# A change to a kernel

A Trainium2 kernel in Tile. Each change is traced through the code before it is run; then its result is given, and at the end why.

## The inputs

From the reference program:

~~~python
D_MODEL = 1024
BATCH = 1
SEQ = 1024
DEPTH = 1
GRID_W = 64
CTX_LEN = 256
D_MIX = D_MODEL
D_SGU = D_MIX // 2
SGU_HEADS = 4
SGU_HEAD_DIM = D_SGU // SGU_HEADS
CHUNK = 128
D_LRU = D_MIX - D_SGU
LRU_HEADS = 8
LRU_HEAD_DIM = D_LRU // LRU_HEADS
CONV_W = 4
CONV_PAD = (1, 2)
RG_C = 8.0
N_EXPERTS = 16
EC_FACTOR = 2
D_EXPERT = 2048
N_MOD = 6
D_IN = 2 * D_SGU + 2 * D_LRU
EPS = 1e-6
kernel_name = "hybrid_sgu_rglru_ecmoe_dit"
_drawn_inputs = setup_inputs
def setup_inputs(seed: int = 0) -> dict:
    key = jax.random.key(seed)
    ks = jax.random.split(key, 32)
    f32 = jnp.float32
    def nrm(k, shape, scale):
        return jax.random.normal(k, shape, f32) * scale
    a0 = jax.random.uniform(ks[20], (DEPTH, 2, D_LRU), f32, 0.9, 0.999)
    p = a0 ** (1.0 / RG_C)
    rg_lam = jnp.log(p) - jnp.log1p(-p)
    return {
        "x": nrm(ks[0], (BATCH, SEQ, D_MODEL), 1.0),
        "c": nrm(ks[1], (BATCH, D_MODEL), 1.0),
        "ctx": nrm(ks[2], (BATCH, CTX_LEN, D_MODEL), 1.0),
        "c_ctx": nrm(ks[3], (D_MODEL,), 1.0),
        "w_mod": nrm(ks[4], (DEPTH, D_MODEL, N_MOD * D_MODEL), 0.5 * D_MODEL ** -0.5),
        "b_mod": nrm(ks[5], (DEPTH, N_MOD * D_MODEL), 0.02),
        "norm1_g": 1.0 + nrm(ks[6], (DEPTH, D_MODEL), 0.02),
        "norm2_g": 1.0 + nrm(ks[7], (DEPTH, D_MODEL), 0.02),
        "w_in": nrm(ks[8], (DEPTH, D_MODEL, D_IN), D_MODEL ** -0.5),
        "sgu_g": 1.0 + nrm(ks[9], (DEPTH, D_SGU), 0.02),
        "sgu_w": nrm(ks[10], (DEPTH, SGU_HEADS, CHUNK, CHUNK), CHUNK ** -0.5),
        "sgu_b": 1.0 + nrm(ks[11], (DEPTH, SGU_HEADS, CHUNK), 0.02),
        "conv_w": nrm(ks[12], (DEPTH, CONV_W, D_LRU), CONV_W ** -0.5),
        "conv_b": nrm(ks[13], (DEPTH, D_LRU), 0.02),
        "rg_wa": nrm(ks[14], (DEPTH, 2, LRU_HEADS, LRU_HEAD_DIM, LRU_HEAD_DIM), LRU_HEAD_DIM ** -0.5),
        "rg_ba": nrm(ks[15], (DEPTH, 2, D_LRU), 0.02),
        "rg_wi": nrm(ks[16], (DEPTH, 2, LRU_HEADS, LRU_HEAD_DIM, LRU_HEAD_DIM), LRU_HEAD_DIM ** -0.5),
        "rg_bi": nrm(ks[17], (DEPTH, 2, D_LRU), 0.02),
        "rg_lam": rg_lam,
        "w_out": nrm(ks[18], (DEPTH, D_MIX, D_MODEL), D_MIX ** -0.5),
        "w_router": nrm(ks[19], (DEPTH, D_MODEL, N_EXPERTS), D_MODEL ** -0.5),
        "w1": nrm(ks[21], (DEPTH, N_EXPERTS, D_MODEL, D_EXPERT), D_MODEL ** -0.5),
        "w3": nrm(ks[22], (DEPTH, N_EXPERTS, D_MODEL, D_EXPERT), D_MODEL ** -0.5),
        "w2": nrm(ks[23], (DEPTH, N_EXPERTS, D_EXPERT, D_MODEL), D_EXPERT ** -0.5),
        "final_g": 1.0 + nrm(ks[24], (D_MODEL,), 0.02),
    }
def setup_inputs(seed=0):
    import zlib
    import numpy as np
    out = dict(_drawn_inputs(seed))
    spreads = {}
    factors = {'norm1_g': 4.958,
     'norm2_g': 8.0,
     'sgu_g': 8.0,
     'sgu_b': 8.0,
     'rg_ba': 8.0,
     'rg_bi': 8.0,
     'final_g': 2.839}
    for name, (base, spread) in spreads.items():
        noise = np.random.default_rng([zlib.crc32(name.encode()), seed]).standard_normal(out[name].shape)
        drawn = base * np.exp(spread * noise) if base else spread * noise
        out[name] = __import__('jax').numpy.asarray(drawn.astype(out[name].dtype))
    for name, factor in factors.items():
        out[name] = (out[name] * factor).astype(out[name].dtype)
    return out
~~~

## The kernel

This version passes the check below. Parts that the changes do not touch are left out, as marked.

~~~python
from contextlib import ExitStack
import concourse.bass as bass
import concourse.tile as tile
from concourse import mybir
from concourse._compat import with_exitstack
F32 = mybir.dt.float32
F32R = mybir.dt.float32r
BF = mybir.dt.bfloat16
I32 = mybir.dt.int32
AF = mybir.ActivationFunctionType
OP = mybir.AluOpType
AX = mybir.AxisListType
S = 1024
D = 1024
CTX = 256
NE = 16
FE = 2048
P = 128
CAP = 128
EPS = 1e-6
RAW = 12
LA = 2
class Two:
    def __init__(self, tiles, n):
        self.tiles, self.n = tiles, n
    def __getitem__(self, ix):
        i = ix[1]
        if isinstance(i, slice):
            h = i.start // self.n
            assert (i.stop - 1) // self.n == h
            i = slice(i.start - h * self.n, i.stop - h * self.n)
        else:
            h, i = divmod(i, self.n)
        return self.tiles[h][(ix[0], i) + tuple(ix[2:])]
@with_exitstack
def hybrid_layer(ctx, tc, x, c, ctxt, c_ctx, w_mod, b_mod, norm1_g, norm2_g, w_in, sgu_g, sgu_w,
                 sgu_b, conv_w, conv_b, rg_wa, rg_ba, rg_wi, rg_bi, rg_lam, w_out, w_router,
                 w1, w3, w2, final_g, out):
    nc = tc.nc
    V, A, PE, G = nc.vector, nc.scalar, nc.tensor, nc.gpsimd
    x = x[0]
    ctxt = ctxt[0]
    out = out[0]
    w_mod, w_in, w_out, w_router = w_mod[0], w_in[0], w_out[0], w_router[0]
    w1, w3, w2 = w1[0], w3[0], w2[0]
    con = ctx.enter_context(tc.tile_pool(name="con", bufs=1))
    rawp = ctx.enter_context(tc.tile_pool(name="raw", bufs=RAW))
    pss = ExitStack()
    psp = pss.enter_context(tc.tile_pool(name="ps", bufs=8, space=bass.MemoryType.PSUM))
    drp = ctx.enter_context(tc.tile_pool(name="dr", bufs=1, space=bass.MemoryType.DRAM))
    ctx.enter_context(tc.manual_schedule())
    x2d = drp.tile([S, D], F32, name="x2d")
    hx2d = drp.tile([S, D], F32, name="hx2d")
    banks = [psp, psp]
    def bank(shape, name, small=0):
        return banks[small].tile(shape, F32, name=name, tag="bk")
    def raw(shape, dt, name):
        return rawp.tile(shape, dt, name=name, tag="raw")
    def raw2(shape, dt, name):
        n = shape[1] // 2
# ... lines 61 to 66 stand in the diff
            q, h = divmod(u, 2)
            r = 4096 // w.shape[2]
            t = raw([P, 2048], F32, "raw")
# ... lines 70 to 75 stand in the diff
        plan(which, w, e)
        while pieces:
            load_next()
    def presplit(n, eng, pool=None):
        while nsplit[0] < min(len(units), n):
            s = units[nsplit[0]][1]
            hi = (pool or sp).tile([P, 2048], F32R, name="hi")
            lo = (pool or sp).tile([P, 2048], F32R, name="lo")
            A.activation(hi, s, AF.Copy)
            eng.tensor_tensor(lo, s, hi, op=OP.subtract)
            ready[nsplit[0]] = (hi, lo)
            nsplit[0] += 1
    def unit(key):
        n = nused[0]
        nused[0] += 1
        assert units[n][0] == key
        presplit(max(n + 1 + LA, min(n + 3 + LA, 8)), V)
        return ready.pop(n)
    plan("1", w1, 0)
    plan("3", w3, 0)
    ph1 = ExitStack()
    wbs, bps, p0s = ExitStack(), ExitStack(), ExitStack()
    edge = wbs.enter_context(tc.tile_pool(name="edge", bufs=1, side="right"))
    edge.tile([P, 56], F32, name="edge_pad")
    wb = wbs.enter_context(tc.tile_pool(name="wb", bufs=2, side="right"))
    bp = bps.enter_context(tc.tile_pool(name="bp", bufs=1, side="right"))
    p0 = p0s.enter_context(tc.tile_pool(name="p0", bufs=1, side="right"))
    prm = p0.tile([72, P], F32, name="prm")
    prm2 = p0.tile([56, P], F32, name="prm2")
    nc.sync.dma_start(prm[0:8], c.rearrange("o (k p) -> (o k) p", p=P))
    A.dma_start(prm[8:16], c_ctx.rearrange("(k p) -> k p", p=P))
    A.dma_start(prm[16:64], b_mod.rearrange("o (k p) -> (o k) p", p=P))
    A.dma_start(prm[64:72], norm1_g.rearrange("o (k p) -> (o k) p", p=P))
    wcols = [1024, 1280, 0, 256, 1536, 1792]
    wraw = {}
    def wblk(n):
        if n // 2 not in wraw:
            t = wb.tile([P, 8, 2 * P], F32, name="wraw")
            col = wcols[n // 2]
            nc.sync.dma_start(t, w_in[:, col:col + 2 * P].rearrange("(k p) f -> p k f", p=P))
            wraw[n // 2] = t
        return wraw[n // 2][:, :, (n % 2) * P:(n % 2 + 1) * P]
    wm0 = {}
    ctx_sb = p0.tile([P, 2, D], F32, name="ctx_sb")
    for k in range(8):
        wm0[k] = raw([P, 2048], F32, "wmod")
        nc.sync.dma_start(wm0[k], w_mod[k * P:(k + 1) * P, 0:2048])
        if k == 3:
            nc.sync.dma_start(ctx_sb, ctxt.rearrange("(t p) d -> p t d", p=P))
    wblk(0)
    xh = [raw2([P, 4, D], F32, "xh") for _ in range(2)]
    for q in range(4):
        nc.sync.dma_start(xh[q // 2][:, q % 2 * 2:q % 2 * 2 + 2],
                          x[q * 256:(q + 1) * 256].rearrange("(t p) d -> p t d", p=P))
    A.preload_act_table_set("natural_log_exp_and_others")
    jp = con.tile([P, P], I32, name="jp")
    G.iota(jp, pattern=[[1, P]], base=0, channel_multiplier=-1)
    ident = con.tile([P, P], F32, name="ident")
    V.tensor_scalar(ident, jp, 0.0, None, op0=OP.is_equal)
    iota_s = con.tile([P, P], F32, name="iota_s")
    G.iota(iota_s, pattern=[[1, P]], base=0, channel_multiplier=0,
           allow_small_or_imprecise_dtypes=True)
    tv = con.tile([P, 8, NE, 2], F32, name="tv")
    G.iota(tv[:, :, :, 0], pattern=[[P, 8], [0, NE]], base=0, channel_multiplier=1,
           allow_small_or_imprecise_dtypes=True)
    for r0, n_, src in ((72, 8, rg_lam.rearrange("o d (b p) -> (o d b) p", p=P)),
                        (80, 8, rg_ba.rearrange("o d (b p) -> (o d b) p", p=P)),
                        (88, 8, rg_bi.rearrange("o d (b p) -> (o d b) p", p=P)),
                        (96, 8, norm2_g.rearrange("o (k p) -> (o k) p", p=P)),
                        (104, 16, conv_w.rearrange("o j (b p) -> (o j b) p", p=P)),
                        (120, 4, conv_b.rearrange("o (b p) -> (o b) p", p=P)),
                        (124, 4, sgu_g.rearrange("o (b p) -> (o b) p", p=P))):
        G.dma_start(prm2[r0 - 72:r0 - 72 + n_], src)
# ... lines 149 to 156 stand in the diff
    pp = bank([P, P], "pp")
    PE.transpose(pp[:, :16], prm[:16], ident[:16, :16])
    V.tensor_copy(cc, pp[:, :16])
    def rstd(dst, ssq, m, n, gap=lambda: None):
        V.tensor_scalar(m, ssq, 1.0 / n, EPS, op0=OP.mult, op1=OP.add)
        A.activation(dst, m, AF.Ln)
        A.activation(dst, dst, AF.Exp, scale=-0.5)
        gap()
        V.tensor_mul(m, m, dst)
        gap()
        V.tensor_mul(m, m, dst)
        gap()
        V.tensor_scalar(m, m, -0.5, 1.5, op0=OP.mult, op1=OP.add)
        gap()
        V.tensor_mul(dst, dst, m)
    cs = con.tile([P, 8, 2], F32, name="cs")
    sc = p0.tile([P, 16], F32, name="sc")
    A.activation(sc, cc, AF.Exp, scale=-1.0)
    V.tensor_scalar(sc, sc, 1.0, None, op0=OP.add)
    V.reciprocal(sc, sc)
    V.tensor_mul(cs.rearrange("p k s -> p s k"), cc.rearrange("p (s k) -> p s k", s=2),
                 sc.rearrange("p (s k) -> p s k", s=2))
    cs4 = p0.tile([P, 8, 4], F32R, name="cs4")
    V.tensor_copy(cs4[:, :, 0:2], cs)
    V.tensor_sub(cs4[:, :, 2:4], cs, cs4[:, :, 0:2])
    mrow = p0.tile([4, 2048], F32, name="mrow")
    junk = p0.tile([P, D], F32, name="junk")
    def row_sq(v, o):
        A.activation(junk, v, AF.Square, accum_out=stat[:, 0, o:o + 1])
    def row_ln(o, n):
        G.tensor_scalar(stat[:, 1, o:o + n], stat[:, 0, o:o + n], 1.0 / D, EPS, op0=OP.mult, op1=OP.add)
        A.activation(stat[:, 2, o:o + n], stat[:, 1, o:o + n], AF.Ln)
        A.activation(stat[:, 2, o:o + n], stat[:, 2, o:o + n], AF.Exp, scale=-0.5)
    def row_nr(o, n):
        m, r = stat[:, 1, o:o + n], stat[:, 2, o:o + n]
        G.tensor_tensor(m, m, r, op=OP.mult)
        G.tensor_tensor(m, m, r, op=OP.mult)
        G.tensor_scalar(m, m, -0.5, 1.5, op0=OP.mult, op1=OP.add)
        G.tensor_tensor(r, r, m, op=OP.mult)
    def row_nrm(v, o):
        V.tensor_scalar(v, v, stat[:, 2, o:o + 1], None, op0=OP.mult)
    lam = prmT[:, 72:80]
    lt = p0.tile([P, 4, 8], F32, name="lt")
    c8 = con.tile([P, 2, 8], F32, name="c8")
    def lam_consts():
        V.tensor_scalar(lt[:, 0], lam, -1.0, None, op0=OP.mult)
        V.tensor_tensor(lt[:, 0], lt[:, 0], lam, op=OP.max)
        A.activation(lt[:, 1], lt[:, 0], AF.Exp, scale=-1.0)
        V.tensor_scalar(lt[:, 2], lt[:, 1], 2.0, None, op0=OP.add)
        V.reciprocal(lt[:, 2], lt[:, 2])
# ... lines 207 to 209 left out
        for n in (15, 13, 11, 9, 7, 5, 3, 1):
            G.tensor_tensor(lt[:, 3], lt[:, 3], lt[:, 2], op=OP.mult)
            G.tensor_scalar(lt[:, 3], lt[:, 3], 1.0 / n, None, op0=OP.add)
# ... lines 213 to 215 left out
        G.tensor_tensor(lt[:, 3], lt[:, 3], lt[:, 0], op=OP.add)
        G.tensor_scalar(c8[:, 0], lt[:, 3], 8.0, None, op0=OP.mult)
        G.tensor_scalar(c8[:, 1], lt[:, 3], -8.0, None, op0=OP.mult)
    def wsplit(n, eng=V):
# ... lines 220 to 222 left out
        A.activation(hi, t, AF.Copy)
        eng.tensor_tensor(lo, t, hi, op=OP.subtract)
        return hi, lo
    pm = [bank([4, 512], "pm") for _ in range(4)]
    ctr = []
    def ctx_t(kp):
        p = bank([P, 2, CTX], "tp")
        for j in range(2):
            k = 2 * kp + j
            for t in range(2):
                PE.transpose(p[:, j, t * P:(t + 1) * P], ctx_sb[:, t, k * P:(k + 1) * P], ident)
        ctr.append(p)
    for k in range(8):
        hi = p0.tile([P, 2048], F32R, name="mhi", bufs=2)
        lo = p0.tile([P, 2048], F32R, name="mlo", bufs=2)
        for c0, n_ in (((0, 4),) if k < 7 else ((0, 1), (1, 1), (2, 1), (3, 1))):
            sl = slice(c0 * 512, (c0 + n_) * 512)
            A.activation(hi[:, sl], wm0[k][:, sl], AF.Copy)
            V.tensor_sub(lo[:, sl], wm0[k][:, sl], hi[:, sl])
            for w in (hi, lo):
                for n in range(c0, c0 + n_):
                    PE.matmul(pm[n], cs4[:, k, :], w[:, n * 512:(n + 1) * 512],
                              start=(k == 0 and w is hi), stop=(k == 7 and w is lo))
        if k == 2:
            pp = bank([P, 72], "pp")
            PE.transpose(pp, prm, ident[:72, :72])
# ... lines 249 to 261 left out
    w_ = [wsplit(0), wsplit(1, G)]
    pt = bank([P, 16, 4], "pmt")
    for j in range(16):
        PE.transpose(pt[:, j], mrow[:, j * P:(j + 1) * P], ident[:4, :4])
    ctx_t(3)
    modc = con.tile([P, 16, 2], F32, name="modc")
    V.tensor_tensor(modc, pt[:, :, 0:2], prmT[:, 16:32].unsqueeze(2).to_broadcast([P, 16, 2]), op=OP.add)
    V.tensor_tensor(modc, pt[:, :, 2:4], modc, op=OP.add)
    A1 = con.tile([P, 8, 2], F32, name="A1")
    V.scalar_tensor_tensor(A1, modc[:, 8:16, :], 1.0,
                           prmT[:, 64:72].unsqueeze(2).to_broadcast([P, 8, 2]),
                           op0=OP.add, op1=OP.mult)
# ... lines 274 to 276 left out
    hcT = [raw([P, 8, CTX], F32R, n) for n in ("hch", "hcl")]
# ... lines 278 to 284 left out
    def modsplit(srcs, k, s, hi, lo):
# ... lines 286 to 288 left out
        for j, src in enumerate(srcs):
            d, sc_, sh_ = t[:, j * w:(j + 1) * w], A1[:, k + j, s:s + 1], sh1[:, k + j, s:s + 1]
            if n in (8, 9, 10, 11, 15, 19):
                A.activation(d, src, AF.Identity, bias=sh_, scale=sc_)
            else:
                V.tensor_scalar(d, src, sc_, sh_, op0=OP.mult, op1=OP.add)
        A.activation(hi, t, AF.Copy)
# ... lines 296 to 307 left out
    mcol = con.tile([P, 4, 8], F32, name="mcol")
    todo = [(g, k) for g in (0, 2, 1, 3) for k in range(8)]
    nload, ndone = [0], [0]
    def mod_load():
        n = nload[0]
        if n < len(todo):
            g, k = todo[n]
            nc.sync.dma_start(ring[:, n % 3], w_mod[k * P:(k + 1) * P, (2 + g) * D:(3 + g) * D])
            nload[0] += 1
    def mod_rows(cnt=1):
        for _ in range(cnt):
# ... lines 319 to 323 left out
            else:
                V.scalar_tensor_tensor(macc, row, cs[:, k, 0:1], macc, op0=OP.mult, op1=OP.add)
            ndone[0] += 1
            mod_load()
    def mod_cols():
        g = todo[ndone[0] - 1][0]
        p = bank([P, 8, 2], "pm")
        for j in range(8):
            PE.matmul(p[:, j], ring[:, 3, j * P:(j + 1) * P], ones, start=True, stop=True)
        V.tensor_tensor(mcol[:, g], p[:, :, 0], prmT[:, 32 + 8 * g:40 + 8 * g], op=OP.add)
    def xx_mm(b, part, w):
        p = bank([P, 512], "px")
        if part == 0:
            p = p[:, :CTX]
        cm_mm(p, w, (hcT, hxT.get(0), hxT.get(1))[part])
        XX[b, part] = p
    xp = [bank([P, 2, CTX], "px")]
    XX[0, 0], XX[1, 0] = xp[0][:, 0], xp[0][:, 1]
    for hf in range(2):
        hxT[hf] = (raw2([P, 8, 512], F32R, "hxh"), raw2([P, 8, 512], F32R, "hxl"))
    tsrc = {}
    def t_step(u):
# ... lines 346 to 349 left out
        tsrc[u] = bank([P, 512], "tp")
        for t in range(4):
            PE.transpose(tsrc[u][:, t * P:(t + 1) * P], xh[hf][:, t, k * P:(k + 1) * P], ident)
# ... lines 353 to 360 left out
    def x_step(u, n):
# ... lines 362 to 364 left out
        else:
            if k == 0:
                XX[n, 1 + hf] = bank([P, 512], "px")
            ks, act, p = (k,), hxT[hf], XX[n, 1 + hf]
        wh, wl = w_[n]
# ... lines 370 to 381 left out
    def lam_all():
        pp = bank([P, 56], "pp")
        PE.transpose(pp, prm2, ident[:56, :56])
# ... lines 385 to 389 left out
    after = {1: lambda: (sq(2), sq(3), nrm(0, 1)), 2: lambda: ln(2, 2), 3: lambda: nrm(2, 3),
             4: lambda: sq(4), 5: lambda: sq(5), 6: lambda: sq(6), 7: lambda: (sq(7), ln(4, 4)),
             8: lambda: nrm(4), 9: lambda: (nrm(5), lam_all()), 10: lambda: nrm(6), 11: lambda: nrm(7)}
# ... lines 393 to 398 left out
    for u in range(20):
        t_step(u)
        m_step(u)
        after.get(u, lambda: None)()
# ... lines 403 to 409 left out
    uT = pu.tile([P, 4, S], F32, name="uT")
    hs = raw2([P, 4, S], F32, "hs")
# ... lines 412 to 417 left out
    XB = CTX + S
    gwr = {}
    def load_gw(b):
        t = gp.tile([P, 2, 2, 64], F32, name="gwr", bufs=2)
        for ty, src in enumerate((rg_wa, rg_wi)):
# ... lines 423 to 425 left out
    def conv(b, part):
# ... lines 427 to 436 left out
        A.activation(dst, p, AF.Identity, bias=prmT[:, 120 + b:121 + b], scale=cw(1))
        V.scalar_tensor_tensor(d3[:, :, 1:], p3[:, :, :w - 1], cw(0), d3[:, :, 1:],
                               op0=OP.mult, op1=OP.add)
        V.scalar_tensor_tensor(d3[:, :, :w - 1], p3[:, :, 1:], cw(2), d3[:, :, :w - 1],
                               op0=OP.mult, op1=OP.add)
        V.scalar_tensor_tensor(d3[:, :, :w - 2], p3[:, :, 2:], cw(3), d3[:, :, :w - 2],
                               op0=OP.mult, op1=OP.add)
    XS = {}
    def xb_split(b):
# ... lines 446 to 448 left out
        A.activation(xbh, xb, AF.Copy)
        V.tensor_sub(xbl, xb, xbh)
        XS[b] = (xbh, xbl)
    def gw_split(b):
        gr_ = gwr.pop(b)
        for hh in range(2):
            pr_ = slice(hh * 64, (hh + 1) * 64)
            s_ = gr_[pr_].rearrange("p a c j -> p (a c) j")
            A.activation(gwh[pr_, :, pr_], s_, AF.Copy)
            V.tensor_sub(gwl[pr_, :, pr_], s_, gwh[pr_, :, pr_])
    def gates_a(b):
        xb = XBT.pop(b)
        xbh, xbl = XS.pop(b)
# ... lines 462 to 468 left out
        for ty, dst, pc in ((1, i, 88), (0, r, 80)):
            for dr in range(2):
                bias = prmT[:, pc + 4 * dr + b:pc + 4 * dr + b + 1]
                for s0, n in ((0, CTX), (CTX, 512), (CTX + 512, 512)):
                    p = bank([P, 512], "pg")[:, :n]
                    mm(p, ty * 2 + dr, s0, n)
                    d0 = s0 if dr == 0 else (S if s0 == 0 else s0 - CTX)
                    A.activation(dst[:, dr, d0:d0 + n], p, AF.Sigmoid, bias=bias)
        G.tensor_tensor(i[:, 0], i[:, 0], xb, op=OP.mult)
        G.tensor_tensor(i[:, 1, :S], i[:, 1, :S], xb[:, CTX:], op=OP.mult)
        G.tensor_tensor(i[:, 1, S:], i[:, 1, S:], xb[:, :CTX], op=OP.mult)
        for dr in range(2):
            j = 4 * dr + b
            A.activation(t[:, dr], r[:, dr], AF.Tanh, scale=c8[:, 1, j:j + 1])
        for dr in range(2):
            j = 4 * dr + b
            q = bp.tile([P, XB], F32, name="gq", tag="bh")
            A.activation(r[:, dr], r[:, dr], AF.Exp, scale=c8[:, 0, j:j + 1])
            V.tensor_mul(q, r[:, dr], r[:, dr])
            V.scalar_tensor_tensor(t[:, dr], q, 1.0, t[:, dr], op0=OP.add, op1=OP.mult)
        GS[b] = (r, i, t)
    def gates_sqrt(b):
# ... lines 491 to 493 left out
        A.activation(t[:, 0], t[:, 0], AF.Sqrt)
        if b < 3:
            xb_split(b + 1)
        A.activation(t[:, 1], t[:, 1], AF.Sqrt)
    def gates_b(b):
        r, i, t = GS.pop(b)
        for dr in range(2):
# ... lines 501 to 504 left out
            V.tensor_tensor_scan(o, a, d, 0.0, op0=OP.mult, op1=OP.add)
        V.tensor_add(hs[:, b], i[:, 0, CTX:], i[:, 1, :S])
    def cm_block(n, w):
        UU[n] = [bank([P, 512], "pu") for _ in range(2)]
        for hf in range(2):
            cm_mm(UU[n][hf], w, hxT[hf])
    def u_evac(b):
        p = UU.pop(4 + b)
        for hf in range(2):
            A.activation(uT[:, b, hf * 512:(hf + 1) * 512], p[hf], AF.Copy)
# ... lines 515 to 532 left out
    for b in range(3):
# ... lines 534 to 551 left out
        if b == 1:
            wu = wsplit(7)
            ring = raw2([P, 4, D], F32, "ring")
            for _ in range(3):
# ... lines 556 to 569 left out
    recT = [pr.tile([P, 4, S], F32R, name=n) for n in ("rech", "recl")]
# ... lines 571 to 573 left out
    def split_wv(h, t):
        if h == 0:
            hi = wvp.tile([P, 8, 2 * P], F32R, name="wvh")
            lo = wvp.tile([P, 8, 2 * P], F32R, name="wvl")
            for k in range(0, 8, 4):
                A.activation(hi[:, k:k + 4], t[:, k:k + 4], AF.Copy)
                V.tensor_sub(lo[:, k:k + 4], t[:, k:k + 4], hi[:, k:k + 4])
            wv[h] = [(hi[:, k], lo[:, k]) for k in range(8)]
        else:
            wv[h] = []
            for k in range(0, 8, 4):
                hi = wb.tile([P, 4, 2 * P], F32R, name="wvh1", tag="wh")
                lo = wb.tile([P, 4, 2 * P], F32R, name="wvl1", tag="wl")
                A.activation(hi, t[:, k:k + 4], AF.Copy)
# ... lines 588 to 595 left out
    def g_split(b, hf):
        t = GG.pop((b, hf))
        sl = slice(hf * 512, (hf + 1) * 512)
        A.activation(recT[0][:, b, sl], t, AF.Copy)
        V.tensor_sub(recT[1][:, b, sl], t, recT[0][:, b, sl])
    def g_evac(*bs, rows=0):
        hv = [(b, hf) for b in bs for hf in (1, 0)]
        for n, (b, hf) in enumerate(hv):
# ... lines 604 to 609 left out
    def row_bcast(dst, col):
        for h in range(2):
            p = bank([P, 512], "rb")
            for j in range(4):
                PE.transpose(p[:, j * P:(j + 1) * P],
                             col[:, 4 * h + j:4 * h + j + 1].to_broadcast([P, P]), ident)
            A.activation(dst[h] if isinstance(dst, list) else dst[:, h * 512:(h + 1) * 512], p, AF.Copy)
# ... lines 617 to 620 left out
    row_bcast(g1row, mcol[:, 0])
# ... lines 622 to 627 left out
    def v_mm(t, h):
        if h == 0:
            PV[t] = bank([P, 512], "pv")
        hi, lo = hxT[t // 4]
        ts = slice((t % 4) * P, (t % 4 + 1) * P)
# ... lines 633 to 638 left out
    def v_evac(t):
# ... lines 640 to 642 left out
        for h in range(4):
            A.activation(junk[:, h * P:(h + 1) * P], gv[:, t, h * P:(h + 1) * P], AF.Square,
                         accum_out=vst[:, 0, 4 * t + h:4 * t + h + 1])
# ... lines 646 to 652 left out
    def spatial_mm(t):
        SPA[t] = p = bank([P, 4, P], "ss")
        for h in range(4):
            PE.matmul(p[:, h], gv[:, t, h * P:(h + 1) * P], wsT[:, h], start=True, stop=True)
    def spatial_ew(t, eng=None):
        p = SPA.pop(t)
        for h in range(4):
            V.scalar_tensor_tensor(gv[:, t, h * P:(h + 1) * P], p[:, h], prmT[:, 124 + h:125 + h],
                                   brow[:, h], op0=OP.mult, op1=OP.add)
        (eng or G).tensor_tensor(uT[:, :, t * P:(t + 1) * P], uT[:, :, t * P:(t + 1) * P],
                        gv[:, t].rearrange("p (h c) -> p h c", h=4), op=OP.mult)
    YH = {}
    def y_split(t):
        yh = pe_.tile([P, 4, P], F32R, name="yh", bufs=2)
        yl = pe_.tile([P, 4, P], F32R, name="yl", bufs=2)
        A.activation(yh, uT[:, :, t * P:(t + 1) * P], AF.Copy)
        (G if t else V).tensor_tensor(yl, uT[:, :, t * P:(t + 1) * P], yh, op=OP.subtract)
        YH[t] = (yh, yl)
# ... lines 671 to 673 left out
    def load_wo2(h, k):
        t = wb.tile([P, 2, D], F32, name="wor", tag="wraw")
# ... lines 676 to 682 left out
    def split_wo(h, ts):
        wo[h] = (raw2([P, 4, D], F32R, "woh"), raw2([P, 4, D], F32R, "wol"))
        hi, lo = wo[h]
        for k0, t in ts:
            for k in range(2):
                A.activation(hi[:, k0 + k], t[:, k], AF.Copy)
# ... lines 689 to 691 left out
    for t in range(4):
# ... lines 693 to 695 left out
        if t == 2:
# ... lines 697 to 699 left out
            gv = raw2([P, 8, 512], F32, "gv")
    wsT, brow = [pr.tile([P, 512], F32, name="gg", bufs=2).rearrange("p (h q) -> p h q", h=4) for _ in range(2)]
    nc.sync.dma_start(brow.rearrange("p a b -> p (a b)"),
                      bass.AP(tensor=sgu_b.tensor, offset=sgu_b.offset, ap=[[0, P], [1, 512]]))
    p = bank([P, 4, P], "ws")
    for h in range(4):
        PE.transpose(p[:, h], wsr[:, h], ident)
# ... lines 707 to 718 left out
    A.preload_act_table_set("natural_log_exp_and_others")
# ... lines 720 to 733 left out
    A.preload_act_table_set("natural_log_exp_and_others")
# ... lines 735 to 738 left out
    pe_ = pes.enter_context(tc.tile_pool(name="pe", bufs=1, side="right"))
# ... lines 740 to 744 left out
    A2 = pe_.tile([P, D], F32, name="A2row")
    SH2 = pe_.tile([P, D], F32, name="SH2row")
    a2c = pe_.tile([P, 8], F32, name="a2c")
    wr = pe_.tile([P, 8, NE], F32, name="wr")
# ... lines 749 to 751 left out
    def x_load(t):
        XR[t] = pe_.tile([P, D], F32, name="xr", bufs=2)
# ... lines 754 to 763 left out
    WS, SS = [[v_[i % 2][:64 * len(g_)] for i, g_ in enumerate(groups)] for v_ in (WS, SS)]
    tri = pe_.tile([P, P], BF, name="tri")
    V.tensor_scalar(tri, jp, 0.0, None, op0=OP.is_gt)
    oneb = pe_.tile([P, P], BF, name="oneb")
    G.memset(oneb, 1.0)
    pre = [pe_.tile([P, 2, 12, NE], BF, name=f"pre{i}") for i in range(4)]
    for v in pre:
        G.memset(v, 0.0)
    def out_mm(t, h, ks=range(4), ns=(0, 1)):
        ts = slice(t * P, (t + 1) * P)
        if t not in PW:
            PW[t] = [bank([P, 512], "pw") for _ in range(2)]
        yh, yl = (recT[0][:, :, ts], recT[1][:, :, ts]) if h else YH[t]
        pw = PW[t]
        wh, wl = wo[h]
        for k in ks:
            st_, en = h == 1 and k == 0, h == 0 and k == 3
            for n in ns:
                PE.matmul(pw[n], yh[:, k], wh[:, k, n * 512:(n + 1) * 512], start=st_, stop=False)
            for n in ns:
                PE.matmul(pw[n], yh[:, k], wl[:, k, n * 512:(n + 1) * 512], start=False, stop=False)
            for n in ns:
                PE.matmul(pw[n], yl[:, k], wh[:, k, n * 512:(n + 1) * 512], start=False, stop=en)
    fills = []
    fills2, done2 = [], [0]
    def fill(n=1):
        for _ in range(n):
# ... lines 791 to 807 left out
        G.tensor_tensor(qkp(dst, q0, nq), qpk(v, q0, nq), qpk(A2, q0, nq), op=OP.mult)
    def norm2_a(t):
# ... lines 810 to 812 left out
        TM[t] = pe_.tile([P, D], F32, name="tm")
        scaled(TM[t], xr, 0, 4)
        nc.sync.dma_start(x2d[t * P:(t + 1) * P], xr)
        H2[t] = pe_.tile([P, D], F32, name="hx2", bufs=2)
        A.activation(H2[t], xr, AF.Square, accum_out=ss[:, t, 0:1])
    def norm2_b(t):
        hx2 = H2[t]
        tm = TM.pop(t)
        rstd(ss[:, t, 1:2], ss[:, t, 0:1], ss[:, t, 2:3], D, fill)
        fill()
        V.scalar_tensor_tensor(hx2, tm, ss[:, t, 1:2], SH2, op0=OP.mult, op1=OP.add)
        nc.sync.dma_start(hx2d[t * P:(t + 1) * P], hx2)
    HT, PL = {}, {}
    def router_t(t, hs=(0, 1)):
# ... lines 827 to 829 left out
        for h in hs:
            p = bank([P, 4, P], "ht")
            for k in range(4):
                PE.transpose(p[:, k], hx2[:, (4 * h + k) * P:(4 * h + k + 1) * P], ident)
            A.activation(HT[t][:, 4 * h:4 * h + 4], p, AF.Copy)
    def router_mm(t):
        hT = HT.pop(t)
        PL[t] = pl = bank([P, NE], "pl")
        for k in range(8):
            PE.matmul(pl, hT[:, k], wr[:, k], start=(k == 0), stop=(k == 7))
    def router_sm(t):
        pl = PL.pop(t)
        V.tensor_reduce(ss[:, t, 4:5], pl, axis=AX.X, op=OP.max, negate=True)
        ex = pe_.tile([P, NE], F32, name="ex", bufs=2)
        A.activation(ex, pl, AF.Exp, bias=ss[:, t, 4:5], accum_out=ss[:, t, 5:6])
        fill()
        V.reciprocal(ss[:, t, 6:7], ss[:, t, 5:6])
        fill()
        V.tensor_scalar(affs[:, t], ex, ss[:, t, 6:7], None, op0=OP.mult)
    def router_w(t):
        pt = bank([NE, P], "pt")
        PE.transpose(pt, affs[:, t], ident)
# ... lines 852 to 854 left out
        for h in range(2):
            A.activation(w[o + st * h:o + st * h + NE], pt[:, h * 64:(h + 1) * 64], AF.Copy)
    def bt(n, f):
        nm = "bt" if f is fills else "bt2"
# ... lines 859 to 871 left out
    def q_sort(i, dst, f=fills):
# ... lines 873 to 878 left out
        c_ = pe_.tile([n, CAP], F32, name="bc" if f is fills else "bc2")
# ... lines 880 to 902 left out
    V.scalar_tensor_tensor(a2c, mcol[:, 2], 1.0, prmT[:, 96:104], op0=OP.add, op1=OP.mult)
    row_bcast(A2, a2c)
    tm = pe_.tile([P, D], F32, name="tm")
    row_bcast(tm, mcol[:, 1])
    V.tensor_copy(qkp(SH2, 0, 4), qpk(tm, 0, 4))
    fgc = con.tile([P, 8], F32, name="fgc")
    fgr = pe_.tile([8, P], F32, name="fgr", tag="bc")
    nc.sync.dma_start(fgr, final_g.rearrange("(k p) -> k p", p=P))
    for t in range(1, 8):
# ... lines 912 to 933 left out
        if t == 1:
            spatial_mm(t + 3)
            pp = bank([P, 8], "pp")
            PE.transpose(pp, fgr, ident[:8, :8])
            V.tensor_copy(fgc, pp)
# ... lines 939 to 945 left out
    xr, hx2, tm = XR[7], pe_.tile([P, D], F32, name="hx2", bufs=2), pe_.tile([P, D], F32, name="tm")
# ... lines 947 to 960 left out
    A.activation(hx2[:, :512], xr[:, :512], AF.Square, accum_out=ss[:, 7, 0:1])
# ... lines 962 to 964 left out
    V.tensor_scalar(m, ss[:, 7, 0:1], 1.0 / D, EPS, op0=OP.mult, op1=OP.add)
# ... lines 966 to 973 left out
    A.preload_act_table_set("sqrt_and_others")
# ... lines 975 to 977 left out
    tvr = ctx.enter_context(tc.tile_pool(name="tvp", bufs=1)).tile([P, 8, NE, 4], F32R, name="tvr")
    sp = ctx.enter_context(tc.tile_pool(name="sp", bufs=LA + 1))
    res_add(7, 1)
    nc.sync.dma_start(x2d[7 * P:], xr)
    load_next(2)
    A.activation(hx2[:, 512:], xr[:, 512:], AF.Square, accum_out=ss[:, 7, 3:4])
    A.activation(rs, ss[:, 7, 3:4], AF.Sqrt, bias=m, scale=1.0 / D)
    A.preload_act_table_set("natural_log_exp_and_others")
# ... lines 986 to 989 left out
    V.reciprocal(rs, rs)
    fill(1)
    for h in range(2):
        sl = slice(h * 512, (h + 1) * 512)
        V.scalar_tensor_tensor(hx2[:, sl], tm[:, sl], rs, SH2[:, sl], op0=OP.mult, op1=OP.add)
# ... lines 995 to 1002 left out
    A.activation(tvr[:, :, :, 1], affs, AF.Copy)
    for i in (0, 3):
        A.activation(tvr[:, :, :, i], tv[:, :, :, 0], AF.Copy)
# ... lines 1006 to 1008 left out
    while fills or fills2:
        fill()
    m = bt(32, fills)
    V.tensor_tensor(m, LS[0], L5[:, ::-1], op=OP.max)
    T = pe_.tile([32, 1], F32, name="T")
    V.tensor_reduce(T, m, axis=AX.X, op=OP.min)
    pb = bank([P, 32], "pb")
    PE.transpose(pb, T.to_broadcast([32, P]), ident[:32, :32])
    tbb = pb[:, None, :NE].to_broadcast([P, 8, NE])
    ge = pe_.tile([P, 2, 8, NE], F32, name="ge")
    V.tensor_tensor(pre[0][:, 0, 4:], affs, tbb, op=OP.is_gt)
    V.tensor_tensor(pre[0][:, 1, 4:], affs, tbb, op=OP.is_equal)
    for i in range(3):
        V.tensor_add(pre[i + 1][:, :, 4:], pre[i][:, :, 4:], pre[i][:, :, 4 - 2 ** i:12 - 2 ** i])
    pg = bank([P, 8, NE], "pg")
    PE.matmul(pg, tri, pre[0][:, 0, 4:], start=True, stop=False)
    PE.matmul(pg, oneb, pre[3][:, 0, 3:11], start=False, stop=True)
    pq = bank([P, 8, NE], "pq")
    PE.matmul(pq, tri, pre[0][:, 1, 4:], start=True, stop=False)
    PE.matmul(pq, oneb, pre[3][:, 1, 3:11], start=False, stop=False)
    PE.matmul(pq, oneb, pre[3][:, 0, 11:12].to_broadcast([P, 8, NE]), start=False, stop=True)
    gt, eq = ge[:, 0], ge[:, 1]
    FAR = 4096.0
    V.scalar_tensor_tensor(gt, pg, -FAR, pre[0][:, 0, 4:], op0=OP.add, op1=OP.mult)
    V.scalar_tensor_tensor(eq, pq, -FAR, pre[0][:, 1, 4:], op0=OP.add, op1=OP.mult)
    V.scalar_tensor_tensor(pos, gt, FAR, eq, op0=OP.add, op1=OP.add)
    pes.close()
    mp = ctx.enter_context(tc.tile_pool(name="mp", bufs=1))
    sxs = ExitStack()
    sx = sxs.enter_context(tc.tile_pool(name="sx", bufs=2))
    xe, ix, xT, sg, hT = {}, {}, {}, {}, {}
    OH = {}
    def route_oh(e):
        oh = mp.tile([P, 8, P], F32R, name="oh", tag="xe", bufs=2)
        V.tensor_tensor(oh, iota_s[:, None, :].to_broadcast([P, 8, P]),
                        pos[:, :, e:e + 1].to_broadcast([P, 8, P]), op=OP.is_equal)
        OH[e] = oh
    def route(e):
        oh = OH.pop(e)
        p = bank([P, 4], "pr", 1)
        for t in range(8):
            PE.matmul(p, oh[:, t], tvr[:, t, e, :], start=(t == 0), stop=(t == 7))
        i = mp.tile([P, 1], I32, name="ix", bufs=4)
# ... lines 1052 to 1059 stand in the diff
                             in_offset=bass.IndirectOffsetOnAxis(ap=i[:, :1], axis=0))
    def transpose_x(e):
        pool = mb if e % 2 else mp
        hi = pool.tile([P, 8, P], F32R, name="xth")
        lo = pool.tile([P, 8, P], F32R, name="xtl")
        for h in range(2):
            p = bank([P, 4, P], "xp", 1)
            for k in range(4):
                PE.transpose(p[:, k], xe[e][:, (4 * h + k) * P:(4 * h + k + 1) * P], ident)
            A.activation(hi[:, 4 * h:4 * h + 4], p, AF.Copy)
            V.tensor_sub(lo[:, 4 * h:4 * h + 4], p, hi[:, 4 * h:4 * h + 4])
        xT[e] = (hi, lo)
    def up(which, e, mid):
        pt = [bank([P, 512], "h" + which) for _ in range(4)]
        hi, lo = xT[e]
        for k in range(8):
            wh, wl = unit((which, e, k))
            for bs in (((0, 1), (2, 3)) if k == 0 else ((0, 1, 2, 3),)):
                for b in bs:
                    PE.matmul(pt[b], hi[:, k], wh[:, b * 512:(b + 1) * 512], start=(k == 0), stop=False)
                for b in bs:
                    PE.matmul(pt[b], hi[:, k], wl[:, b * 512:(b + 1) * 512], start=False, stop=False)
                for b in bs:
# ... lines 1083 to 1088 stand in the diff
        A.activation(s.rearrange("t j p -> t p j"), pt[b].rearrange("t (p j) -> t p j", j=4), AF.Silu)
        sg.setdefault(e, []).append(s)
    def silu(e, pt):
        for b in range(4):
            silu1(e, pt, b)
    def hidden(e, pt):
        for b in range(4):
            s = sg[e][b]
            V.tensor_mul(s, s, pt[b].rearrange("t (p j) -> t j p", j=4))
    def transpose_h(e, bs):
        for b in bs:
            p = bank([P, 4, P], "hp", 1)
            for j in range(4):
                PE.transpose(p[:, j], sg[e][b][:, j], ident)
            hi = mb.tile([P, 4, P], F32R, name="hth", bufs=4)
            lo = mb.tile([P, 4, P], F32R, name="htl", bufs=4)
            A.activation(hi, p, AF.Copy)
            V.tensor_sub(lo, p, hi)
            hT[e, b] = (hi, lo)
    def down(e, mid={}):
        pt = [bank([P, 512], "ye") for _ in range(2)]
        for u in range(8):
            wh, wl = unit(("2", e, u))
            hi, lo = hT[e, u // 2]
            for j2 in range(2):
                j = (u % 2) * 2 + j2
                st_, en = (u == 0 and j2 == 0), (u == 7 and j2 == 1)
                for n in range(2):
                    PE.matmul(pt[n], hi[:, j], wh[:, j2 * 1024 + n * 512:j2 * 1024 + n * 512 + 512],
                              start=st_, stop=False)
                for n in range(2):
                    PE.matmul(pt[n], hi[:, j], wl[:, j2 * 1024 + n * 512:j2 * 1024 + n * 512 + 512],
                              start=False, stop=False)
                for n in range(2):
                    PE.matmul(pt[n], lo[:, j], wh[:, j2 * 1024 + n * 512:j2 * 1024 + n * 512 + 512],
# ... lines 1124 to 1138 stand in the diff
    load_next(1, G)
    while pieces:
        load_next()
    presplit(3, V)
    route_oh(1)
    presplit(4, V, sx)
    presplit(5, V, sx)
    pss.close()
    for i, n in enumerate((6, 2)):
        banks[i] = ctx.enter_context(tc.tile_pool(name=f"ps{n}", bufs=n, space=bass.MemoryType.PSUM,
# ... lines 1149 to 1154 stand in the diff
    gap = ctx.enter_context(tc.tile_pool(name="gap", bufs=1))
# ... lines 1156 to 1162 stand in the diff
            load("1", w1, e + 1)
        if e < NE - 2:
            load("2", w2, e)
        if nxt:
            load("3", w3, e + 1)
        if e == NE - 2:
            load("2", w2, e)
        if not nxt:
            load("2", w2, e)
        mid = {}
        if nxt:
            mid[2] = lambda: transpose_x(e + 1)
        if e + 2 < NE:
            mid[3] = lambda: route_oh(e + 2)
            mid[6] = lambda: route(e + 2)
        if nxt:
            hidden(e, up("3", e, mid))
            p1 = up("1", e + 1, {2: lambda: transpose_h(e, (0, 1)), 4: lambda: transpose_h(e, (2, 3))})
            if e + 2 < NE:
                down(e, {u: lambda b=b: silu1(e + 1, p1, b) for b, u in enumerate((0, 2, 4, 6))})
# ... lines 1183 to 1285 stand in the diff
_OUTS = [((1, 1024, 1024), 'float32')]
def kernel(**inputs):
    import numpy as _np
    import concourse.bacc as _bacc
    import concourse.tile as _tile
    from concourse import mybir as _mybir
    from concourse.bass_utils import run_bass_kernel_spmd as _run
    nc = _bacc.Bacc("TRN2", target_bir_lowering=False, num_devices=1)
    arrays, args = {}, []
    for name in _INS:
        a = _np.ascontiguousarray(inputs[name])
        arrays[f"in_{name}_dram"] = a
        args.append(nc.dram_tensor(f"in_{name}_dram", a.shape, _mybir.dt.from_np(a.dtype),
                                   kind="ExternalInput").ap())
    for i, (shape, dtype) in enumerate(_OUTS):
        dt = _mybir.dt.from_np(_np.dtype(dtype))
        args.append(nc.dram_tensor(f"out_{i}_dram", shape, dt, kind="ExternalOutput").ap())
    with _tile.TileContext(nc) as tc:
        hybrid_layer(tc, *args)
    r = _run(nc, [arrays], core_ids=[0])
    got = tuple(r.results[0][f"out_{i}_dram"] for i in range(len(_OUTS)))
    return got[0]
~~~

## The check

Each version is built for the chip and then run in the instruction-level simulator with its race detector on. The run must end, and the outputs must be finite and agree with the reference within bounds. A version can fail by a data race, a semaphore race, a deadlock, NaN or inf, wrong values, a read of memory that it has not written, or a refusal by the build. The simulator fills memory that was never written with NaN and refuses most reads of bytes that still belong to an earlier tile. Tile gives a tile its slot at its first write; tiles of one tag take their slots in the order in which the code first writes them, while other ready work may be reordered; a deadlock over slots is found when the kernel is built.

## Change 1, to the kernel above

~~~diff
--- before.py
+++ after.py
@@ -61,6 +61,7 @@
         return Two([raw([shape[0], n] + shape[2:], dt, name) for _ in range(2)], n)
     units, ready, pieces = [], {}, []
     nsplit, nused = [0], [0]
+    behind, at = {}, {}
     def load_next(n=1, queue=nc.sync):
         for _ in range(n):
             which, w, e, u = pieces.pop(0)
@@ -70,6 +71,7 @@
             src = w[e, q * P * r:(q + 1) * P * r, :].rearrange("(p k) f -> p (k f)", p=P)
             queue.dma_start(t, src[:, h * 2048:(h + 1) * 2048])
             units.append(((which, e, u), t))
+            behind.get((which, e, u), lambda: None)()
     def plan(which, w, e):
         pieces.extend((which, w, e, u) for u in range(8))
     def load(which, w, e):
@@ -149,8 +151,6 @@
     ones = con.tile([P, 2], F32, name="ones")
     V.memset(ones, 1.0)
     pos = con.tile([P, 8, NE], F32, name="pos")
-    epst = con.tile([P, 1], F32, name="epst")
-    V.memset(epst, EPS)
     stat = con.tile([P, 3, 10], F32, name="stat")
     prmT = con.tile([P, P], F32, name="prmT")
     cc = p0.tile([P, 16], F32, name="cc")
@@ -1052,8 +1052,6 @@
         g = mp.tile([P, 1], F32, name="gate", bufs=4)
         V.tensor_copy(i, p[:, 0:1])
         V.tensor_reduce(g, p[:, 1:3], axis=AX.X, op=OP.add)
-        if e == NE - 1:
-            V.tensor_copy(ixf, p[:, 0:1])
         ix[e] = (i, g)
         xe[e] = mp.tile([P, D], F32, name="xe", bufs=2)
         G.indirect_dma_start(out=xe[e], out_offset=None, in_=hx2d,
@@ -1083,6 +1081,8 @@
                     PE.matmul(pt[b], lo[:, k], wh[:, b * 512:(b + 1) * 512], start=False, stop=(k == 7))
             if k in mid:
                 mid[k]()
+            for f in at.get((which, e, k), ()):
+                f()
         return pt
     def silu1(e, pt, b):
         s = mb.tile([P, 4, P], F32, name="sg", bufs=4)
@@ -1124,15 +1124,63 @@
                               start=False, stop=en)
             if u in mid:
                 mid[u]()
-        ye = mb.tile([P, D], F32, name="ye")
+            for f in at.get(("2", e, u), ()):
+                f()
         i, g = ix[e]
+        if e + 1 == NE:
+            return pt, g
+        ye = mp.tile([P, D], F32, name="ye", tag="xe", bufs=2)
         for n in range(2):
             V.scalar_tensor_tensor(ye[:, n * 512:(n + 1) * 512], pt[n], g, g2row[:, n * 512:(n + 1) * 512],
                                    op0=OP.mult, op1=OP.mult)
-        if e + 1 < NE:
-            G.indirect_dma_start(out=x2d, out_offset=bass.IndirectOffsetOnAxis(ap=i[:, :1], axis=0),
-                                 in_=ye, in_offset=None, compute_op=OP.add)
-        return ye
+        G.indirect_dma_start(out=x2d, out_offset=bass.IndirectOffsetOnAxis(ap=i[:, :1], axis=0),
+                             in_=ye, in_offset=None, compute_op=OP.add)
+    fs = mp.tile([P, 4, 12], F32, name="fs")
+    FN = {}
+    def f_slot(j):
+        FN[j] = raw([P, 2, D], F32, "fn")
+        return FN[j]
+    def f_load(j):
+        nc.sync.dma_start(f_slot(j)[:, 0], x2d[j * P:(j + 1) * P])
+    def f_gather(j, e):
+        G.indirect_dma_start(out=FN[j][:, 0], out_offset=None, in_=x2d,
+                             in_offset=bass.IndirectOffsetOnAxis(ap=ix[e][0][:, :1], axis=0))
+    def f_square(j):
+        A.activation(FN[j][:, 1], FN[j][:, 0], AF.Square, scale=1.0 / 32.0, accum_out=fs[:, 0, j:j + 1])
+        m = fs[:, 1, j:j + 1]
+        V.tensor_scalar(m, fs[:, 0, j:j + 1], EPS, None, op0=OP.add)
+    def f_rstd(j):
+        m, r, t = (fs[:, i, j:j + 1] for i in (1, 2, 3))
+        V.tensor_scalar(r, m, -0.5, None, op0=OP.pow)
+        V.tensor_mul(t, m, r)
+        V.tensor_mul(t, t, r)
+        V.tensor_scalar(t, t, -0.5, 1.5, op0=OP.mult, op1=OP.add)
+        V.tensor_mul(r, r, t)
+    def f_out(j, e=None):
+        f_rstd(j)
+        o = FN[j][:, 1]
+        V.scalar_tensor_tensor(o, FN[j][:, 0], fs[:, 2, j:j + 1], fg, op0=OP.mult, op1=OP.mult)
+        if e is None:
+            G.dma_start(out[j * P:(j + 1) * P], o)
+        else:
+            f_scatter(j, e)
+    def f_scatter(j, e):
+        G.indirect_dma_start(out=out, out_offset=bass.IndirectOffsetOnAxis(ap=ix[e][0][:, :1], axis=0),
+                             in_=FN[j][:, 1], in_offset=None)
+    def when(which, e, u, *fs_):
+        at.setdefault((which, e, u), []).extend(fs_)
+    order = [(w_, e_, u_) for e in (NE - 4, NE - 3) for w_, e_ in (("1", e + 1), ("2", e), ("3", e + 1))
+             for u_ in range(8)] + [("1", NE - 1, u_) for u_ in range(8)]
+    for j in range(8):
+        behind[order[6 * j + 5]] = lambda j=j: f_load(j)
+        when(*order[6 * j + 5], lambda j=j: f_square(j))
+        when(*order[6 * j + 6], lambda j=j: f_out(j))
+    for j, n in ((8, 26), (9, 50)):
+        e = NE - 12 + j
+        behind[order[n]] = lambda j=j: f_slot(j)
+        when(*order[n], lambda j=j, e=e: f_gather(j, e))
+        when(*order[n + 4], lambda j=j: f_square(j))
+        when(*order[n + 5], lambda j=j, e=e: f_out(j, e))
     load_next(2)
     route_oh(0)
     route(0)
@@ -1149,6 +1197,8 @@
                                                   reuse_waits="tile"))
     g2row = mp.tile([P, D], F32, name="g2row")
     row_bcast(g2row, mcol[:, 3])
+    fg = mp.tile([P, D], F32, name="fg")
+    row_bcast(fg, fgc)
     transpose_x(0)
     p1 = up("1", 0, {1: lambda: route(1)})
     sxs.close()
@@ -1156,7 +1206,6 @@
     gap.tile([P, 32], F32, name="gap_pad")
     mb = ctx.enter_context(tc.tile_pool(name="mb", bufs=1))
     silu(0, p1)
-    ixf = mp.tile([P, 1], F32, name="ixf")
     for e in range(NE):
         nxt = e + 1 < NE
         if nxt:
@@ -1183,103 +1232,27 @@
             else:
                 silu(e + 1, p1)
         else:
-            A.preload_act_table_set("sqrt_and_others")
-            iw = mp.tile([P, S], F32, name="iw", tag="xe", bufs=2)
-            G.iota(iw, pattern=[[1, S]], base=0, channel_multiplier=0, allow_small_or_imprecise_dtypes=True)
-            ohT = mp.tile([P, S], F32R, name="ohT", tag="xth")
-            V.tensor_scalar(ohT, iw, ixf, None, op0=OP.is_equal)
-            fg = mp.tile([P, D], F32, name="fg", tag="xe", bufs=2)
-            row_bcast(fg, fgc)
             hidden(e, up("3", e, mid))
             down(e - 1, {u: lambda b=b: transpose_h(e, (b,)) for b, u in enumerate((1, 3, 5, 7))})
-    xf = [raw2([P, 4, D], F32, "xf") for _ in range(2)]
-    fs = mp.tile([P, 3, 8], F32, name="fs")
-    for q in range(4):
-        nc.sync.dma_start(xf[q // 2][:, q % 2 * 2:q % 2 * 2 + 2],
-                          x2d[q * 256:(q + 1) * 256].rearrange("(t p) d -> p t d", p=P))
-    ye = down(NE - 1)
-    yh = mb.tile([P, D], F32R, name="yh", tag="xth")
-    yl = mb.tile([P, D], F32R, name="yl", tag="xtl")
+    f_slot(10)
+    f_gather(10, NE - 2)
+    f_slot(11)
+    f_gather(11, NE - 1)
+    when("2", NE - 1, 5, lambda: f_square(10))
+    when("2", NE - 1, 6, lambda: f_out(10, NE - 2))
+    pt, g = down(NE - 1)
+    x, o = FN[11][:, 0], FN[11][:, 1]
     for n in range(2):
         sl = slice(n * 512, (n + 1) * 512)
-        A.activation(yh[:, sl], ye[:, sl], AF.Copy)
-        V.tensor_sub(yl[:, sl], ye[:, sl], yh[:, sl])
-    FP, XS = {}, {}
-    def spread(t, add):
-        v = xf[t // 4][:, t % 4]
-        FP[t] = [bank([P, 512], "fp") for _ in range(2)]
-        for n in range(2):
-            sl = slice(n * 512, (n + 1) * 512)
-            p = FP[t][n]
-            if add:
-                PE.matmul(p, ident, v[:, sl], start=True, stop=False)
-            PE.matmul(p, ohT[:, t * P:(t + 1) * P], yh[:, sl], start=not add, stop=False)
-            PE.matmul(p, ohT[:, t * P:(t + 1) * P], yl[:, sl], start=False, stop=True)
-        if add:
-            XS[t] = FP[t]
-    def residual(t):
-        v = xf[t // 4][:, t % 4]
-        for n in range(2):
-            V.tensor_add(v[:, n * 512:(n + 1) * 512], v[:, n * 512:(n + 1) * 512], FP[t][n])
-        XS[t] = [v]
-    fo = {}
-    def square(t):
-        if t not in fo:
-            fo[t] = raw([P, 2, D], F32, "fo")
-        w = D // len(XS[t])
-        for n, v in enumerate(XS[t]):
-            A.activation(fo[t][:, 1, n * w:(n + 1) * w], v, AF.Square, accum_out=fs[:, n, t:t + 1])
-        m = epst
-        if len(XS[t]) > 1:
-            m = fs[:, 0, t:t + 1]
-            A.activation(m, m, AF.Identity, bias=epst, scale=1.0 / D)
-        A.activation(fs[:, 2, t:t + 1], fs[:, len(XS[t]) - 1, t:t + 1], AF.Sqrt, bias=m, scale=1.0 / D)
-    GM = set()
-    def gains(t):
-        fo[t] = raw([P, 2, D], F32, "fo")
-        G.tensor_tensor(fo[t][:, 0], XS[t][0], fg, op=OP.mult)
-        GM.add(t)
-    def finish(t):
-        o, r = fo[t][:, 0], fs[:, 2, t:t + 1]
-        V.reciprocal(r, r)
-        w = D // len(XS[t])
-        for n, v in enumerate(XS[t]):
-            sl = slice(n * w, (n + 1) * w)
-            if t in GM:
-                V.tensor_scalar(o, o, r, None, op0=OP.mult)
-            else:
-                V.scalar_tensor_tensor(o[:, sl], v, r, fg[:, sl], op0=OP.mult, op1=OP.mult)
-        nc.sync.dma_start(out[t * P:(t + 1) * P], o)
-    for t, add in ((0, False), (1, False), (5, False), (2, True), (3, True)):
-        spread(t, add)
-    residual(0)
-    square(0)
-    residual(1)
-    gains(1)
-    square(1)
-    finish(0)
-    residual(5)
-    gains(5)
-    spread(6, False)
-    spread(7, False)
-    square(2)
-    finish(1)
-    square(5)
-    finish(2)
-    spread(4, True)
-    residual(6)
-    gains(6)
-    square(3)
-    finish(5)
-    finish(3)
-    square(6)
-    residual(7)
-    gains(7)
-    finish(6)
-    square(4)
-    finish(4)
-    square(7)
-    finish(7)
+        V.scalar_tensor_tensor(o[:, sl], pt[n], g, g2row[:, sl], op0=OP.mult, op1=OP.mult)
+        V.tensor_add(x[:, sl], x[:, sl], o[:, sl])
+        A.activation(o[:, sl], x[:, sl], AF.Square, scale=1.0 / 32.0, accum_out=fs[:, 2 * n, 11:12])
+    V.scalar_tensor_tensor(fs[:, 1, 11:12], fs[:, 0, 11:12], EPS, fs[:, 2, 11:12], op0=OP.add, op1=OP.add)
+    f_rstd(11)
+    for n in range(2):
+        sl = slice(n * 512, (n + 1) * 512)
+        V.scalar_tensor_tensor(o[:, sl], x[:, sl], fs[:, 2, 11:12], fg[:, sl], op0=OP.mult, op1=OP.mult)
+    f_scatter(11, NE - 1)
 _INS = ['x', 'c', 'ctx', 'c_ctx', 'w_mod', 'b_mod', 'norm1_g', 'norm2_g', 'w_in', 'sgu_g', 'sgu_w',
         'sgu_b', 'conv_w', 'conv_b', 'rg_wa', 'rg_ba', 'rg_wi', 'rg_bi', 'rg_lam', 'w_out', 'w_router',
         'w1', 'w3', 'w2', 'final_g']
~~~

### Trace

1. Hunks in order.
 - `behind, at` dicts; `load_next` calls a `behind` hook after each weight load.
 - `epst` and its memset go, with its uses in the old tail.
 - `route` drops the `ixf` copy.
 - `up` and `down` run `at` hooks after each k or u.
 - `down`: `ye` moves from `mb` to `mp` tag "xe"; the last expert returns `pt, g`.
 - New `fs` [P,4,12] and `f_*` helpers. `FN[j]` tiles [P,2,D] F32 use tag "raw" (12 slots).
 - Hooks over `order`: j=0..7 row tiles, j=8,9 gathers for experts 12 and 13.
 - `fg` becomes its own `mp` tile, broadcast before the loop.
 - The old one-hot tail goes. Gathers 10 and 11 (experts 14, 15) and a fused ending replace it.

2. Are the final rows right? `f_load(0..3)` hangs behind order[5], [11], [17], [23], issued at the start of iteration 12, after the code of `down(11)`. `f_load(4..7)` hangs behind order[29], [35], [41], [47], at the start of iteration 13, after `down(12)`. Tokens of experts 12 to 15 are gathered again after their own add, except that expert 15's add is made on chip in `x`. The last write of each row carries all its adds, and `x2d` is a pool tile, so its reads and adds get tracked edges. The arithmetic holds.

3. Does the load order match use? Iteration e loads "1" e+1, "2" e, "3" e+1. Use is `up("3", e)`, `up("1", e+1)`, `down(e)`. `order` has "1"13, "2"12, "3"13, "1"14, "2"13, "3"14, "1"15, the same stream that `assert units[n][0] == key` enforces.

4. Norm pieces: Square with scale 1/32 sums to the mean of squares, since (1/32)² = 1/1024. `m` adds EPS, `r = m**-0.5`, and one Newton step refines it. For j=11, `fs[:, 0]` and `fs[:, 2]` take the halves before `f_rstd` overwrites slot 2. Every operand is written before its read, and VectorE takes one PSUM tensor, `pt[n]`.

5. Tag "xe", two slots: one iteration writes `oh(e+2)`, `xe[e+2]`, `ye(e)`. `oh` follows `transpose_x(e+1)`, which frees `xe[e+1]`; `xe[e+2]` is gathered after the route matmuls, which free `oh`; `ye(e)` takes a slot freed by those matmuls or by the scatter of the older `ye`. No cycle. `ix` with 4 buffers: at the last use of `ix[12]` only 13, 14 and 15 have followed, so it survives.

6. Space, bytes: raw 12·8192 = 98304; sp 3·2·8192 = 49152; mp xe 8192, xth and xtl 8192, g2row and fg 8192, fs 192, small columns at most 256; mb sg, hth, htl 24576 and xth, xtl 8192; tvr 2048; gap 128. That is 207424. Printed `con` tiles add about 4200, giving some 211600 against about 212,800. `sx` at 32768 equals `mb`. It fits on printed names; a left-out `con` tile could change that only if over 1 KiB.

7. Raw ring with j=0: FN[0] is written right after unit order[5]'s load. Its user on ScalarE comes at that unit's consumption, and it needs a slot from a tile 12 first writes back, already split by then. `presplit` at consumption of unit n reaches unit n+2. It closes for j=0..7.

8. FN[8] differs: `behind[order[n]] = lambda j=j: f_slot(j)` with n=26 only calls `raw(...)`; nothing is written there. Its first write is `f_gather(8, 12)`, run by the `at` hook at consumption of order[26] = ("1", 14, 2). Where does that stand among first writes of tag "raw"? Iteration 13 begins with `load("1", w1, 14)`, then "2" 13 and "3" 14, each draining `pieces`. All loads order[24..47] and FN[4..7] are therefore written in code before `up("3", 13)`, and before the gather. Since a slot is given at the first write, the `f_slot` call reserves nothing: FN[8] comes after order[47] and FN[7].

9. Count back from FN[8]: FN[7], units 47 to 42, FN[6], units 41 to 38 make twelve tiles. With those twelve holding all slots, FN[8] needs the tile before them, unit 37, released. Unit 37 is split at consumption of unit 35.

10. Who must run before that split? `when(*order[n + 4], ...)` puts `f_square(8)` at consumption of order[30]: ScalarE's Square reads FN[8][:, 0]. The `A.activation(hi, s, AF.Copy)` for unit 37 is written later on the same engine. The Trainium skill's PSUM page describes the ScalarE, VectorE and GpSimd queues as strict FIFO, and the kernel asks for `manual_schedule()`. So gather waits for unit 37's split, that split waits behind `f_square(8)`, and `f_square(8)` waits for the gather.

11. Could ScalarE's order be relaxed to escape? There is a second link on GpSimd. `f_out(4)` at order[30] issues `G.dma_start(out...)`, written after the gather at 26. FN[4], first written after unit 29, is freed only by that store. A tile 12 writes later (unit 39, past FN[5] at 35) needs that slot, and it precedes FN[8]. So the GpSimd queue alone also closes a cycle. What exactly `manual_schedule` lets move is not printed; this is the one soft point.

12. FN[9] repeats the pattern: slot call at order[50], gather after iteration 14's remaining loads. FN[10] and FN[11] are gathered beside their `f_slot`, after every load and after `down(14)`, so they are free of it.

13. Another suspicion: `out` now gets row stores and scatters over the same rows, all as GpSimd DMAs. The DMA page says two DMAs on one engine are not ordered without a completion semaphore. `out` is an argument, not a pool tile; whether Tile tracks it is not printed. A race there is possible, but it would show only at run time.

14. Ranking: the slot cycle of FN[8] is fixed by code order and is met at build, before any run. The `out` overlap is second and uncertain. The forecast is a deadlock over the "raw" slots, unless slots were bound at the `tile()` call.

Verdict before the run: it deadlocks (chance of passing: 33 in 100).

### Result

The version deadlocked.

~~~text
DeadlockException: Deadlock detected!
Tile raw_11105 (needed by I-11106, InstDMACopy from kernel.py::72) is waiting for a slot of tag 'raw' (without tag= or offset=, a tile's tag is its name) of pool 'raw' (bufs=12); all of that tag's slots are held by fn_11075, fn_11089, fn_11103, raw_11083, raw_11085, raw_11087, raw_11091, raw_11093, raw_11095, raw_11097, raw_11099, raw_11101.
If the tiles on a line above must be live at the same time, raise bufs= for their tag or give some of them another tag.
  line 1276, in kernel: with _tile.TileContext(nc) as tc:
~~~

## Trying a fix

Steps 8 to 11 found it. `fn_11075`, `fn_11089` and `fn_11103` are FN[4] to FN[6]; `raw_11105` is order[42]; the nine held `raw` tiles are units 33 to 41. The gathers for FN[8] and FN[9] must be written where `f_slot` stands.

~~~diff
--- before.py
+++ after.py
@@ -1178,6 +1178,5 @@
     for j, n in ((8, 26), (9, 50)):
         e = NE - 12 + j
-        behind[order[n]] = lambda j=j: f_slot(j)
-        when(*order[n], lambda j=j, e=e: f_gather(j, e))
+        behind[order[n]] = lambda j=j, e=e: (f_slot(j), f_gather(j, e))
         when(*order[n + 4], lambda j=j: f_square(j))
         when(*order[n + 5], lambda j=j, e=e: f_out(j, e))
~~~

The gathers now follow `down(12)` and `down(13)` in code, so they see those adds. Before FN[8] only units 18 to 26, FN[2] and FN[3] can still hold slots, eleven of twelve; FN[9] has the same count with units 42 to 50, FN[6] and FN[7]. Their earlier place on GpSimd blocks no release they need, but leaves no spare slot. The overlapping writes to `out` and the space total remain untested risks. Chance of passing: 77 in 100.

The patched version was refused by the build.

~~~text
DOES NOT COMPILE: (TensorScalarPtr: I-10886)Source Kernel "kernel:"File "kernel.py",line 1154 [INTERNAL_ERROR] [NCC_IXCG864] ISA check failed
 6# 0x000056350463859B in bin/walrus_driver
[cut]
~~~

### A second try, on top of the first

The first try removed the slot deadlock: the build now gets past slot allocation, and a fault that it hid shows. The cut message reports `ISA check failed` for `TensorScalarPtr` I-10886 at `kernel.py` line 1154. Counting from the hunk that starts at after.py line 1124 gives `V.tensor_scalar(r, m, -0.5, None, op0=OP.pow)` in `f_rstd`; the first patch removed a line only further down. Change 1 added it, and it is the only printed `OP.pow`. The other operations there, multiply and add, also stand in the passing kernel, so the power is the likely refusal. A repair has to supply a first estimate of `m**-0.5` by accepted instructions. `AF.Sqrt` followed by `V.reciprocal`, as in the old tail, does so. The Newton lines can stay, and all callers share `f_rstd`.

~~~diff
--- before.py
+++ after.py
@@ -1152,5 +1152,6 @@
     def f_rstd(j):
         m, r, t = (fs[:, i, j:j + 1] for i in (1, 2, 3))
-        V.tensor_scalar(r, m, -0.5, None, op0=OP.pow)
+        A.activation(r, m, AF.Sqrt)
+        V.reciprocal(r, r)
         V.tensor_mul(t, m, r)
         V.tensor_mul(t, t, r)
~~~

Both instructions occur in the accepted kernel on fp32 columns, and `m` stays intact for the Newton step. No tile or space is added. ScalarE now waits for VectorE's `m`, which needs only the earlier Square, so no cycle forms. Sqrt sits between Silu calls and relies on table loads placed by the build. Remaining risks are a second refused instruction, the writes to `out`, and the space total; these weigh less than the closed fault. Chance of passing: 82 in 100.

The patched version passed the check.

The pass confirms that the line with `OP.pow` was what the build refused, and that the gathers beside `f_slot` close no slot cycle. It does not show which property of that instruction was refused, and the patched version was not run on a chip. Both patches cure their faults. The gathers now stand before their iterations' later loads, holding slots longer. The first try's "must" is too strong: by the rule, any first write of the tile where `f_slot` stands takes its slot there. The all-VectorE estimate is given up: each `f_rstd` adds a ScalarE Sqrt, and those of FN[0] to FN[9] stand among the Silu calls. The Ln and Exp pair of `rstd` would be another form.

## Why change 1 failed

The rule that decides the case is stated under "The check": a tile gets its slot at its first write, and tiles of one tag are first written in the order of the code. A call that only makes the tile therefore takes no slot. Before the change every "raw" tile of the expert loop was a weight piece, whose `queue.dma_start` follows `raw(...)` at once, so first-write order agreed with use.

The second fault follows another rule: an instruction that Tile can order must still pass the back end's ISA check, which comes later and was hidden by the deadlock. The kernel before the change reached its inverse roots through Ln and Exp, or through `AF.Sqrt` and `V.reciprocal`, and had no printed `OP.pow`.

On a chip. The build stops while the instructions are being ordered, so no program exists and nothing reaches a chip.

The trace in hindsight. The forecast was right about the deadlock, and steps 8 and 10 decided it: the empty `f_slot` reservation, then `f_square(8)` ahead of a split on ScalarE.

Step 9 is false in "FN[8] needs the tile before them, unit 37, released". Its twelve end at unit 38, so by its own count the tile to be released is unit 38. The stall also comes earlier, at order[42] with unit 33 unsplit.

Step 11 is false in "(unit 39, past FN[5] at 35)": units 30 to 35, FN[5] and 36 to 40 make twelve, so it is unit 40. "needs that slot" is false too: units 40, 41 and FN[6] got slots while FN[4] kept its own. So "the GpSimd queue alone also closes a cycle" does not follow. The stores of FN[4] to FN[7] all stand behind the gather, but eight slots would still turn over if ScalarE and VectorE could go on splitting. VectorE meets the same block as ScalarE: the `m` of `f_square(8)` waits for the Square and stands before the `lo` of unit 33.

Step 3 is false as a rule for every iteration e: iteration 14 loads "1" 15, "3" 15, "2" 14, and `down(14)` stands in iteration 15. The stream that it gives for `order` is right, so nothing turns on this.

Step 4 took the line `r = m**-0.5` for sound by its arithmetic and did not ask whether the build accepts the power; it was refused once the deadlock was gone.

Step 12's FN[9] cycle was not run by itself, as the first patch moved both gathers. Step 13's overlap on `out` remains in the patched version, which still calls both `f_out(j)` and `f_out(j, e)`, and the race detector reported nothing.

To carry over. When a hook is meant to reserve a pool slot ahead of later loads, check that it contains the tile's first write. Then check whether an in-order engine meets a reader of that tile before the work that frees slots for the loads written ahead of it. Check too that each operation new to the kernel is one that the build accepts, since a deadlock can hide its refusal.
